# A change to a kernel

A Trainium2 kernel in raw Bass. Each change is traced through the code before it is run; then its result is given, and at the end why.

## The inputs

From the reference program:

~~~python
D_MODEL = 1024
BATCH = 1
SEQ = 512
DEPTH = 1
CTX_LEN = 256
GRID_W = 64
RET_W = D_MODEL // 2
RET_HEADS = 4
RET_HEAD_DIM = RET_W // RET_HEADS
FOURIER_W = D_MODEL - RET_W
FOURIER_GROUPS = 4
FOURIER_GROUP_DIM = FOURIER_W // FOURIER_GROUPS
MIX_W = RET_W + FOURIER_W
IN_W = 4 * RET_W + FOURIER_W
D_FF = ((8 * D_MODEL // 3 + 127) // 128) * 128
CONV_WIDTH = 3
CHUNK = 128
ROPE_BASE = 10000.0
NORM_EPS = 1e-6
N_MOD = 6
CONV_WIDTH_2 = D_MODEL // 2
CONV_KERNEL = 31
N_HEADS = 8
HEAD_DIM = 64
ATT_WIDTH = N_HEADS * HEAD_DIM
N_BRANCH = 2
D_FF_2 = -(-8 * D_MODEL // (3 * 256)) * 256
IN_COLS = 2 * CONV_WIDTH_2 + 3 * ATT_WIDTH + N_BRANCH * D_MODEL
Q_BLOCK = 128
EPS = 1e-6
_drawn_inputs = setup_inputs
def setup_inputs(seed=0):
    out = dict(first_inputs(seed))
    for name, value in second_inputs(seed + 1).items():
        if name != "x":
            out[name + "_2"] = value
    return out
def setup_inputs(seed=0):
    import zlib
    import numpy as np
    out = dict(_drawn_inputs(seed))
    spreads = {}
    factors = {'conv_b': 5.012,
     'pre_mix_g_2': 5.974,
     'post_mix_g_2': 6.766,
     'pre_ffn_g_2': 16.84,
     'post_ffn_g_2': 29.122,
     'conv_b_2': 8.0,
     'conv_ln_g_2': 29.369,
     'conv_ln_b_2': 28.141}
    for name, (base, spread) in spreads.items():
        noise = np.random.default_rng([zlib.crc32(name.encode()), seed]).standard_normal(out[name].shape)
        drawn = base * np.exp(spread * noise) if base else spread * noise
        out[name] = __import__('jax').numpy.asarray(drawn.astype(out[name].dtype))
    for name, factor in factors.items():
        out[name] = (out[name] * factor).astype(out[name].dtype)
    return out
~~~

## The kernel

This version passes the check below. Parts that the changes do not touch are left out, as marked.

~~~python
from contextlib import ExitStack
import numpy as np
import concourse.bass as bass
from concourse import mybir
P = 128
D, L, LC = 1024, 512, 256
KT = D // P
TT, TC = L // P, LC // P
HEADS, HD = 4, 128
RET = HEADS * HD
GROUPS = 4
FF = ((8 * D // 3 + 127) // 128) * 128
FT = FF // P
ROW = 64
NH2, HD2 = 8, 64
CW = 512
CT = CW // P
TAPS = 31
# ... lines 19 to 56 left out
def build(nc, weights, ada, x_t, ctx_t, vecs, rope, band, pos, csd, masks, out):
    F, R = mybir.dt.float32, mybir.dt.float32r
    ALU, ACT = mybir.AluOpType, mybir.ActivationFunctionType
    mult, add, sub = ALU.mult, ALU.add, ALU.subtract
    stack = ExitStack()
    with stack:
        KB = 1024
# ... lines 64 to 69 left out
        def over(name, shape, at, dt=F):
            return nc.alloc_sbuf_tensor_at(name, shape, dt, offset=int(at))
        xT = fix("xT", [P, KT, L])
        H0 = base[0]
        hH, hL = fix("hH", [P, KT, L], R), fix("hL", [P, KT, L], R)
# ... lines 75 to 78 left out
        ones = fix("ones", [P, P])
# ... lines 80 to 82 left out
        rstd = fix("rstd", [P, L])
        scratch = fix("scratch", [P, 2, L])
        ada_acc = fix("ada_acc", [P, 2, 256])
        mod0 = fix("mod0", [P, 16, 2])
        mod = fix("mod", [P, 2 * ADA_LATER])
        gm = fix("gm", [P, 2, KT])
# ... lines 89 to 93 left out
        U = base[0]
# ... lines 95 to 97 left out
        qH, qL = over("qH", [P, HEADS, L], U + 32 * KB, R), over("qL", [P, HEADS, L], U + 40 * KB, R)
        ktmp = over("ktmp", [P, 4, L], U + 32 * KB)
        tmp0 = over("tmp0", [P, 4, L], U + 32 * KB)
        kctmp = over("kctmp", [P, 2, 256], U + 40 * KB)
        sH, sL = over("sH", [P, 2, HEADS, P], U + 48 * KB, R), over("sL", [P, 2, HEADS, P], U + 52 * KB, R)
        hcH, hcL = over("hcH", [P, KT, LC], U + 56 * KB, R), over("hcL", [P, KT, LC], U + 64 * KB, R)
        qtmp = over("qtmp", [P, 4, L], U + 56 * KB)
        kcH, kcL = over("kcH", [P, TC, 2, 256], U + 72 * KB, R), over("kcL", [P, TC, 2, 256], U + 76 * KB, R)
        m0row = over("m0row", [2, 16 * P], U + 64 * KB)
# ... lines 107 to 112 stand in the diff
        csdH, csdL = over("csdH", [P, 256], U + 93.5 * KB, R), over("csdL", [P, 256], U + 94.5 * KB, R)
        decay = (over("decay0", [P, BAND], U + 56 * KB), over("decay1", [P, BAND], U + 96 * KB))
        sqacc = over("sqacc", [P, L], U + 99.5 * KB)
        xi = over("xi", [P, 2, L], U + 59.5 * KB)
        aF = over("aF", [P, 2, L], U + 63.5 * KB)
        aH, aL = over("aH", [P, 2, L], U + 67.5 * KB, R), over("aL", [P, 2, L], U + 71.5 * KB, R)
# ... lines 119 to 127 left out
        uT, cacc = over("uT", [P, CT, L], U), over("cacc", [P, CT, L], U + 8 * KB)
        q2H, q2L = over("q2H", [P, 4, L], U + 16 * KB, R), over("q2L", [P, 4, L], U + 24 * KB, R)
        k2H, k2L = over("k2H", [P, 4, L], U + 32 * KB, R), over("k2L", [P, 4, L], U + 40 * KB, R)
        v2H, v2L = over("v2H", [P, TT, CW], U + 48 * KB, R), over("v2L", [P, TT, CW], U + 56 * KB, R)
        gates = over("gates", [P, 16, L], U + 64 * KB)
        mgH, mgL = over("mgH", [P, KT, L], U + 64 * KB, R), over("mgL", [P, KT, L], U + 80 * KB, R)
        spH = (over("spH0", [P, 1280], H0, R), over("spH1", [P, 1280], U + 96 * KB, R))
        spL = (over("spL0", [P, 1280], H0 + 5 * KB, R), over("spL1", [P, 1280], U + 101 * KB, R))
        atH, atL = over("atH", [P, 2, L], H0 + 10 * KB, R), over("atL", [P, 2, L], H0 + 14 * KB, R)
        maskR = over("maskR", [P, 4, P], H0 + 18 * KB, R)
        sptmp = over("sptmp", [P, 2, L], H0 + 20 * KB)
# ... lines 139 to 145 stand in the diff
        class Sems:
            def __getattr__(self, name):
                if name not in sems:
# ... lines 149 to 154 left out
        def v(name, i, n=1):
            return vec[:, VAT[name] + i:VAT[name] + i + n]
# ... lines 157 to 163 left out
        class Chain:
            def __init__(self, eng, sem):
                self.eng, self.sem, self.n, self.extra = eng, sem, 0, None
            def link(self, ins):
                self.n += 1
                ins.then_inc(self.sem, 1)
                self.eng.wait_ge(self.sem, self.n if self.extra is None else self.extra + self.n)
# ... lines 171 to 176 left out
        def _(sp):
            sp.dma_start(vec[:, :], vecs).then_inc(s.vec_in, 16)
            sp.dma_start(ctxT[:, :, :], ctx_t).then_inc(s.ctx_in, 16)
            sp.dma_start(ident2[:, :], masks[0:2, 0, 0:2]).then_inc(s.ident2_in, 16)
            for i in range(ADA_FIRST):
                sp.dma_start(adaf[:, i, :], ada[i]).then_inc(adaf_in[i], 16)
                if i == 1:
                    for j in range(2):
                        half = slice(j * KT // 2, (j + 1) * KT // 2)
                        sp.dma_start(xT[:, half, :], x_t[:, half, :]).then_inc(s.x_in, 16)
# ... lines 187 to 234 left out
            for k in range(KT):
                sp.wait_ge(s.x_new, 3 * KT + k + 1)
                sp.dma_start(out[:, k, :], xT[:, k, :]).then_inc(s.out_done, 16)
            sp.wait_ge(s.out_done, 16 * KT)
        @block.gpsimd
        def _(pool):
            nc.gpsimd.memset(eps[:, :], EPS).then_inc(s.eps_ready, 1)
            nc.gpsimd.memset(ones[:, :], 1.0).then_inc(s.ones_ready, 1)
        @block.scalar
        def _(act):
            A = nc.scalar.activation
            own = Chain(act, s.act_own)
            def split_hi(c, slot, first=False):
# ... lines 248 to 250 left out
                A(WH[:, slot, :], raw[:, slot, :], ACT.Copy).then_inc(s.hi_done, 1)
            def norm_hi(m, tmp, hi, width, mul_s, done_s, shift):
                for k in range(KT):
                    act.wait_ge(mul_s, m * KT + k + 1)
                    A(hi[:, k, :], tmp[:, k % 4, 0:width], ACT.Identity, bias=shift(k)).then_inc(done_s, 1)
            def inverse_root(to, mean_of, scale, ready):
                own.link(A(to, mean_of, ACT.Ln, bias=eps[:, :], scale=scale))
                A(to, to, ACT.Exp, scale=-0.5).then_inc(ready, 1)
            def pin_ln_exp():
                act.preload_act_table_set("natural_log_exp_and_others")
            act.wait_ge(s.vec_in, 16)
            A(csil[:, :, 0], v("c", 0, KT), ACT.Silu).then_inc(s.csil_ready, 1)
            A(csil[:, :, 1], v("cc", 0, KT), ACT.Silu).then_inc(s.csil_ready, 1)
            A(csil2[:, :], v("c2", 0, KT), ACT.Silu).then_inc(s.csil_ready, 1)
# ... lines 265 to 290 stand in the diff
            act.wait_ge(s.lg_ready, 1)
            for d in range(2):
                for h in range(HEADS):
                    A(zeta[:, d, h, :], v("mpos", d * TC, TC), ACT.Exp,
                      scale=lg[:, 0, d * HEADS + h:d * HEADS + h + 1]).then_inc(s.zeta_exp, 1)
# ... lines 296 to 310 stand in the diff
                    act.wait_ge(summed, i - 1)
                A(tmp[0:64, i % 2, :], pb[64:128, :], ACT.Copy)
                A(tmp[64:128, i % 2, :], pb[0:64, :], ACT.Copy).then_inc(swapped, 1)
                act.wait_ge(summed, i + 1)
                A(dst[:, head, :], tmp[:, 2 + i % 2, :], ACT.Copy).then_inc(hi, 1)
            def states_hi(p):
                act.wait_ge(s.state_done, p + 1)
                A(sH[:, :, 2 * p:2 * p + 2, :],
                  bank[3][:, :].rearrange("p (d h e) -> p d h e", d=2, h=2), ACT.Copy).then_inc(s.state_hi, 1)
            for p in range(2):
# ... lines 321 to 325 left out
                for tt in range(TC):
# ... lines 327 to 329 left out
                    A(kcH[:, tt, :, :], kctmp[:, :, :], ACT.Copy).then_inc(s.kc_hi, 1)
                split_hi(2 * p + 2, 0)
                for n in range(2):
                    act.wait_ge(s.mm_done, done(2 * p + 1, n, 3))
                    A(vH[:, 2 * n:2 * n + 2, 256 * p:256 * p + 256],
                      bank[n][:, :].rearrange("p (t e) -> p t e", t=2), ACT.Copy).then_inc(s.v_hi, 1)
                act.wait_ge(s.mm_done, done(2 * p + 1, 2, 3))
                A(vcH[:, :, :], bank[2][:, :].rearrange("p (t e) -> p t e", t=2), ACT.Copy).then_inc(s.vc_hi, 1)
# ... lines 338 to 347 left out
            def token_decays(h):
                if h:
                    act.wait_ge(s.cross_read, h)
                A(xi[:, 0, :], posT[:, :], ACT.Exp, scale=lg[:, 0, h:h + 1]).then_inc(s.xi_ready, 1)
                A(xi[:, 1, :], posT[:, :], ACT.Exp, scale=lg[:, 1, HEADS + h:HEADS + h + 1],
                  bias=lg[:, 2, HEADS + h:HEADS + h + 1]).then_inc(s.xi_ready, 1)
            def o_square(h):
                act.wait_ge(s.o_sum, h + 1)
                A(scratch[:, 1, :], oT[:, h, :], ACT.Square).then_inc(s.osq_ready, 1)
# ... lines 357 to 387 left out
            for g in range(GROUPS + 1):
                for n in range(2):
# ... lines 390 to 395 left out
                    A(fcH[:, g % 2, 2 * n:2 * n + 2, :], bank[n][:, :].rearrange("p (t e) -> p t e", t=2),
                      ACT.Copy).then_inc(s.fc_hi, 1)
                if g:
                    act.wait_ge(s.mm_done, dft_done(g - 1))
                    A(mixH[:, 3 + g, :], bank[4 + (g - 1) % 2][:, :], ACT.Copy).then_inc(s.mix_hi, 1)
            split_hi(C_G, 0)
            for p in range(2):
                split_hi(C_G + p + 1, 1 - p)
                for n in range(2):
# ... lines 405 to 408 left out
                    A(scratch[:, i % 2, :], bank[n][:, :], ACT.Silu).then_inc(s.g_silu, 1)
                    act.wait_ge(s.g_mul, i + 1)
                    A(mixH[:, i, :], scratch[:, i % 2, :], ACT.Copy).then_inc(s.mix_hi, 1)
            def out_squares(m, n, done_at):
# ... lines 413 to 420 left out
                A(to, bank[n % 4][:, :], ACT.Square).then_inc(s.ysq_ready, 1)
            def out_root(m):
                act.wait_ge(s.ystat_done, m + 1)
# ... lines 424 to 431 left out
            def down_square(m, c0, skip):
                pin_ln_exp()
                for p in range(4):
                    for j in range(3):
                        if 3 * p + j != skip:
                            split_hi(c0 + 3 * p + j + 1, (3 * p + j + 1) % 2)
                    for n in range(2):
# ... lines 439 to 445 stand in the diff
            def next_norm(m):
                squares_of_x(m)
# ... lines 448 to 450 left out
                norm_hi(m, tmp1, hH, L, s.norm_mul, s.h_hi, lambda k: mod[:, at + k:at + k + 1])
# ... lines 452 to 455 left out
            with act.Fori(0, FT // 2) as i:
                for j in range(2):
                    for x, tmp in enumerate((tA, tB)):
# ... lines 459 to 461 left out
                        A(tmp[:, j, :], bank[2 * j + x][:, :], ACT.Identity, bias=vec[:, bass.ds(2 * i + b, 1)],
                          scale=vec[:, bass.ds(2 * i + w, 1)]).then_inc(s.conv_mid, 1)
                    split_hi(2 * i + (C_UP + j + 2), j)
                    act.wait_ge(s.bank_free, 4 * i + (B_UP + 2 * j + 1))
                    A(tA[:, j, :], tA[:, j, :], ACT.Silu).then_inc(s.ffn_silu, 1)
                    act.wait_ge(s.ffn_mul, 2 * i + j + 1)
                    A(GH[:, bass.ds(2 * i + j, 1), :], tB[:, j:j + 1, :], ACT.Copy).then_inc(s.ffn_hi, 1)
            down_square(1, C_DOWN, 0)
            next_norm(2)
            for i in range(4):
# ... lines 472 to 475 left out
                else:
                    act.wait_ge(s.h_lo, 3 * KT)
                A(scratch[:, i % 2, :], bank[2 * (i % 2) + 1][:, :], ACT.Sigmoid).then_inc(s.u_sig, 1)
            for c0, ready in ((C_K2, s.k2_hi), (C_V2, s.v2_hi), (C_Q2, s.q2_hi)):
                for i in range(4):
# ... lines 481 to 484 left out
                    if c0 == C_K2:
                        A(k2H[:, i, :], bank[i][:, :], ACT.Copy).then_inc(ready, 1)
                    elif c0 == C_V2:
                        A(v2H[:, 2 * n:2 * n + 2, 256 * (i // 2):256 * (i // 2) + 256],
                          bank[i][:, :].rearrange("p (t e) -> p t e", t=2), ACT.Copy).then_inc(ready, 1)
                    else:
                        A(q2H[:, i, :], bank[i][:, :], ACT.Copy, scale=HD2 ** -0.5).then_inc(ready, 1)
            for p in range(8):
                split_hi(C_GATES + p + 1, (p + 1) % 2)
                for n in range(2):
# ... lines 495 to 500 stand in the diff
            for i in range(4 * NH2 + 4):
                k = i - 4
                z, sp_, w = bank[Z_BANKS[i % 6]], sptmp[:, i % 2, 0:P * (i % 4 + 1)], P * (i % 4 + 1)
                if i < 4 * NH2:
# ... lines 505 to 515 left out
                if i < 4 * NH2:
                    act.wait_ge(s.sp_abs, i + 1)
                    A(sp_, sp_, ACT.Exp, scale=-1.0).then_inc(s.sp_exp, 1)
                if k >= 0:
                    act.wait_ge(s.at_exp, k + 1)
                    if k >= 2:
                        act.wait_ge(s.pv2_done, k - 1)
                    A(atH[:, k % 2, 0:w], atF[:, k % 2, 0:w], ACT.Copy).then_inc(s.at_hi, 1)
# ... lines 524 to 540 stand in the diff
                    act.wait_ge(s.mg_sum, n + 1)
                    A(mgH[:, n, :], scratch[:, 0, :], ACT.Copy).then_inc(s.mg_hi, 1)
            out_norm_square(2, C_O)
            next_norm(3)
            act.preload_act_table(ACT.Silu)
            with act.Fori(0, FT // 2) as i:
                for j in range(2):
                    split_hi(2 * i + (C_UP2 + j + 1), 1 - j)
                    act.wait_ge(s.mm_done, 32 * i + done(C_UP2 + j, 0, 2))
                    A(tA[:, j, :], bank[2 * j][:, :], ACT.Silu).then_inc(s.ffn2_silu, 1)
                    act.wait_ge(s.bank_free, 4 * i + (B_UP2 + 2 * j + 2))
                    A(GH[:, bass.ds(2 * i + j, 1), :], tB[:, j:j + 1, :], ACT.Copy).then_inc(s.ffn2_hi, 1)
            down_square(3, C_DOWN2, 11)
        @block.vector
        def _(dve):
            V = nc.vector
            TT_, TS, STT = V.tensor_tensor, V.tensor_scalar, V.scalar_tensor_tensor
            own = Chain(dve, s.dve_own)
            def split_lo(c, slot):
                dve.wait_ge(s.hi_done, c + 1)
                TT_(WL[:, slot, :], raw[:, slot, :], WH[:, slot, :], sub).then_inc(s.lo_done, 1)
# ... lines 562 to 578 left out
                    ada_half_job(a, slot, half, c_col)
            ada_next = [0]
            def ada_now():
# ... lines 582 to 593 stand in the diff
                        dve.wait_ge(hi_s, m * KT + q + 1)
                        STT(lo[:, q, :], tmp[:, q % 4, 0:width], shift(q), hi[:, q, :], add, sub).then_inc(lo_s, 1)
            dve.wait_ge(s.vec_in, 16)
# ... lines 597 to 602 stand in the diff
            TS(lg[:, 2, :], lg[:, 0, :], float(L + 1), None, mult).then_inc(s.lg_ready, 1)
            dve.wait_ge(s.csil_ready, 3)
            for i in range(FT // 2):
                own.link(V.tensor_copy(csil_up[:, i, :], csil[:, :, 0] if JOBS_UP + i < 16 else csil2[:, :]))
            dve.wait_ge(s.zeta_exp, 2 * HEADS)
            own.link(TS(zeta[:, :, :, :], zeta[:, :, :, :], HD ** -0.5, None, mult))
            dve.wait_ge(s.csd_hi, 1)
            TT_(csdL[:, :], csd_in[:, :], csdH[:, :], sub).then_inc(s.csd_lo, 1)
            split_lo(0, 0)
            dve.wait_ge(s.mod0_done, 4)
            for j in range(2):
                b3 = bank[4][:, 0:32].rearrange("p (n j) -> p n j", j=2)
# ... lines 615 to 628 stand in the diff
                    dve.wait_ge(s.rope_in, 16)
                dve.wait_ge(swapped, i + 1)
                TT_(tmp[:, 2 + i % 2, :], pb[:, :], ropeT[:, 0, :], mult)
                own.link(TT_(tmp[:, i % 2, :], tmp[:, i % 2, :], ropeT[:, 1, :], mult))
                TT_(tmp[:, 2 + i % 2, :], tmp[:, 2 + i % 2, :], tmp[:, i % 2, :], add).then_inc(summed, 1)
                dve.wait_ge(hi_s, i + 1)
                TT_(lo[:, head, :], tmp[:, 2 + i % 2, :], hi[:, head, :], sub).then_inc(lo_s, 1)
            def states_lo(p):
                dve.wait_ge(s.state_hi, p + 1)
                TT_(sL[:, :, 2 * p:2 * p + 2, :], bank[3][:, :].rearrange("p (d h e) -> p d h e", d=2, h=2),
                    sH[:, :, 2 * p:2 * p + 2, :], sub).then_inc(s.state_lo, 1)
            for p in range(2):
# ... lines 641 to 646 left out
                for tt in range(TC):
# ... lines 648 to 656 left out
                    TT_(kcL[:, tt, :, :], kctmp[:, :, :], kcH[:, tt, :, :], sub).then_inc(s.kc_lo, 1)
                ada_now()
                split_lo(2 * p + 2, 0)
                for n in range(2):
                    dve.wait_ge(s.v_hi, 2 * p + n + 1)
                    TT_(vL[:, 2 * n:2 * n + 2, 256 * p:256 * p + 256],
                        bank[n][:, :].rearrange("p (t e) -> p t e", t=2),
                        vH[:, 2 * n:2 * n + 2, 256 * p:256 * p + 256], sub).then_inc(s.v_lo, 1)
# ... lines 665 to 804 left out
            def modulation(summed, a, b, read):
                dve.wait_ge(s.ada_summed, summed)
                bias = v("b_ada", 16 + a, b - a) if b <= 32 else v("b_ada2", a - 32, b - a)
# ... lines 808 to 813 left out
            with dve.Fori(0, FT // 2) as i:
                own.enter(i, 2 * (2 + 3))
                for j in range(2):
# ... lines 817 to 825 left out
                    for x, (t, b, w) in enumerate(views):
                        STT(t[:, :, 0:ROW - 1], b[:, :, 1:ROW], vec[:, bass.ds(2 * i + w + 4 * FT, 1)],
                            t[:, :, 0:ROW - 1], mult, add).then_inc(s.bank_free, 1)
# ... lines 829 to 831 left out
                    TT_(tB[:, j, :], tA[:, j, :], tB[:, j, :], mult).then_inc(s.ffn_mul, 1)
# ... lines 833 to 842 left out
            for i in range(4):
                split_lo(C_U + i + 1, (i + 1) % 2)
                dve.wait_ge(s.u_sig, i + 1)
                TT_(uT[:, i, :], bank[2 * (i % 2)][:, :], scratch[:, i % 2, :], mult).then_inc(s.bank_free, 2)
# ... lines 847 to 850 left out
            conv_n = [0]
            def conv_taps(count):
                for _ in range(count):
                    o = conv_n[0]
                    if o == TAPS * CT:
                        return
                    conv_n[0] += 1
                    shift, k = divmod(o, CT)
                    w = v("cw2", (TAPS - 1 - shift) * CT + k)
                    if shift == 0:
                        dve.wait_ge(s.bank_free, B_K2)
                        TS(cacc[:, k, :], uT[:, k, :], w, v("cb2", k), mult, add).then_inc(s.conv_tap, 1)
                    else:
                        dve.wait_ge(s.conv_tap, o - 3)
                        STT(cacc[:, k, shift:L], uT[:, k, 0:L - shift], w, cacc[:, k, shift:L], mult, add)\
                            .then_inc(s.conv_tap, 1)
            for c0, ready in ((C_K2, s.k2_hi), (C_V2, s.v2_hi), (C_Q2, s.q2_hi)):
                for i in range(4):
# ... lines 869 to 875 stand in the diff
                    elif c0 == C_V2:
                        at = slice(256 * (i // 2), 256 * (i // 2) + 256)
                        ins = TT_(v2L[:, 2 * n:2 * n + 2, at], bank[i][:, :].rearrange("p (t e) -> p t e", t=2),
                                  v2H[:, 2 * n:2 * n + 2, at], sub)
                    else:
                        ins = STT(q2L[:, i, :], bank[i][:, :], HD2 ** -0.5, q2H[:, i, :], mult, sub)
# ... lines 882 to 888 stand in the diff
                    w = P * (k % 4 + 1)
                    dve.wait_ge(s.sp_ln, k + 1)
                    if k >= 2:
                        dve.wait_ge(s.sp_lo, k - 1)
                    STT(spF[:, k % 2, 0:w], bank[Z_BANKS[k % 6]][:, 0:w], 0.0, sptmp[:, k % 2, 0:w], ALU.max, add)\
# ... lines 894 to 903 left out
                if 0 <= i - 4 < 4 * NH2:
# ... lines 905 to 907 left out
                    TT_(atL[:, k % 2, 0:w], atF[:, k % 2, 0:w], atH[:, k % 2, 0:w], sub).then_inc(s.at_lo, 1)
                if i >= 9 and i % 4 == 1:
                    h = (i - 9) // 4
                    r = 64 * (h % 2)
                    dve.wait_ge(s.pv2_done, 4 * h + 4)
                    V.tensor_copy(q2H[r:r + 64, h // 2, :], bank[4 + h % 2][r:r + 64, :]).then_inc(s.o2_hi, 1)
# ... lines 914 to 929 stand in the diff
                    n = 2 * p + x
                    dve.wait_ge(s.mm_done, done(C_MERGE + p, x, 2))
                    if n:
                        dve.wait_ge(s.mg_lo, n)
                    TT_(scratch[:, 0, :], gates[:, n, :], bank[2 * x][:, :], mult)
                    TT_(scratch[:, 1, :], gates[:, 8 + n, :], bank[2 * x + 1][:, :], mult).then_inc(s.bank_free, 2)
                    dve.wait_ge(s.bank_free, B_MERGE + 2 * (n + 1))
                    TT_(scratch[:, 0, :], scratch[:, 0, :], scratch[:, 1, :], add).then_inc(s.mg_sum, 1)
                    dve.wait_ge(s.mg_hi, n + 1)
                    TT_(mgL[:, n, :], scratch[:, 0, :], mgH[:, n, :], sub).then_inc(s.mg_lo, 1)
            out_phase(2, C_O, B_O)
            with dve.Fori(0, FT // 2) as i:
                for j in range(2):
# ... lines 943 to 945 left out
                    TT_(tB[:, j, :], tA[:, j, :], bank[2 * j + 1][:, :], mult).then_inc(s.bank_free, 2)
# ... lines 947 to 951 left out
        def _(pe):
            mm = nc.tensor.matmul
# ... lines 954 to 961 left out
            def project(o, slot, n, src_h, src_l, ks, start=True, stop=True, ready=None):
                for x, (kb, k) in enumerate(ks):
                    if ready is not None:
                        pe.wait_ge(ready[0], ready[1] + k + 1)
# ... lines 966 to 970 left out
            def ada_sum(a, slot, col):
                pe.wait_ge(s.ada_read, 2 * a + 2)
                for j in range(2):
                    ins = mm(bank[7][:, col(j)], ada_acc[:, slot, P * j:P * j + P], ones[:, 0:1], start=True, stop=True,
                             skip_group_check=True)
                ins.then_inc(s.ada_summed, 1)
            def ada_now():
                a = ada_next[0] - 1
                ada_next[0] += 1
                if a < 0:
                    return
# ... lines 982 to 994 stand in the diff
                if q == 0:
                    pe.wait_ge(s.ident2_in, 16)
                for j in range(4):
                    t = 4 * q + j
                    ins = mm(bank[4][:, 2 * t:2 * t + 2], m0row[:, P * t:P * t + P], ident2[:, :], start=True,
                             stop=True, skip_group_check=True)
                ins.then_inc(s.mod0_done, 1)
            for c in range(ADA_FIRST):
                pe.wait_ge(adaf_in[c], 16)
                for k in range(KT):
# ... lines 1005 to 1013 stand in the diff
            have(0)
            for p in range(2):
                slot, c = 0, 2 * p
                have(c)
                for n in range(2):
                    if p:
                        pe.wait_ge(s.v_lo, n + 1)
                    project(bank[n][:, :], slot, n, hH, hL, ALL, ready=(s.h_lo, 0))\
# ... lines 1022 to 1035 left out
                for tt in range(TC):
# ... lines 1037 to 1042 left out
                    for k in range(KT):
                        pe.wait_ge(s.hc_lo, k + 1)
# ... lines 1045 to 1111 left out
            for p in range(2):
                have(C_F + p)
                for n in range(2):
# ... lines 1115 to 1118 left out
                    project(bank[2 + n][:, :], p, n, hH, hL, ALL).then_inc(s.mm_done, step(n, 2))
# ... lines 1120 to 1152 left out
            for p in range(2):
                have(C_G + p)
                for n in range(2):
# ... lines 1156 to 1159 left out
                    project(bank[n][:, :], p, n, hH, hL, ALL).then_inc(s.mm_done, step(n, 2))
                ada_now()
            def out_stat(m):
                pe.wait_ge(s.ysq_used, 6 * m + 6)
                mm(bank[4][:, :], ones[:, :], sqacc[:, :], start=True, stop=False)
                pe.wait_ge(s.ysq_ready, (m + 1) * KT)
# ... lines 1166 to 1172 stand in the diff
                pe.wait_ge(s.bank_free, t - 3)
            def out_phase(m, c0, free0, src_h, src_l, ready, jobs=0):
                for p in range(4):
# ... lines 1176 to 1189 left out
            def down_phase(m, c0, free0, ready):
                for p in range(4):
                    for j in range(3):
# ... lines 1193 to 1195 left out
                        for n in range(2):
# ... lines 1197 to 1199 left out
                            ins = project(bank[t % 4][:, :], c % 2, n, GH, GL, ks, j == 0, j == 2,
                                          ready=(ready, 0) if p == 0 and n == 0 else None)
# ... lines 1202 to 1214 left out
            with pe.Fori(0, FT // 2) as i:
                for j in range(2):
                    have(2 * i + (C_UP + j))
                    for x in range(2):
                        pe.wait_ge(s.bank_free, 4 * i + (B_UP + 2 * j + x - 3))
                        if j == 0 and x == 0:
                            project(bank[0][:, :], 0, 0, hH, hL, ALL, ready=(s.h_lo, KT)).then_inc(s.mm_done, 1)
                        else:
                            project(bank[2 * j + x][:, :], j, x, hH, hL, ALL).then_inc(s.mm_done, step(x, 2))
# ... lines 1224 to 1227 left out
            for i in range(4):
                have(C_U + i)
                for x in range(2):
                    free(B_U + 2 * i + x)
                    project(bank[2 * (i % 2) + x][:, :], i % 2, x, hH, hL, ALL,
                            ready=(s.h_lo, 2 * KT) if i == x == 0 else None).then_inc(s.mm_done, step(x, 2))
                a = JOBS_DOWN + 11 + i
                ada_sum(a, (a + 1) % 2, lambda jj: slice(2 * a + jj, 2 * a + jj + 1))
            for c0, free0 in ((C_K2, B_K2), (C_V2, B_V2), (C_Q2, B_Q2)):
                for i in range(4):
# ... lines 1238 to 1248 left out
                    else:
                        ins = project(bank[i][:, :], c % 2, n, hH, hL, ALL)
                    ins.then_inc(s.mm_done, step(n, 2))
            for i in range(16):
                if i % 2 == 0:
                    have(C_GATES + i // 2)
                if i < 4:
                    free(B_MERGE + i)
# ... lines 1257 to 1264 stand in the diff
                    j, w = 3 - x, P * (x + 1)
                    r = slice(64 * (h % 2), 64 * (h % 2) + 64)
# ... lines 1267 to 1287 left out
                if i >= 5:
# ... lines 1289 to 1291 left out
                    if x == 0 and h >= 2:
                        pe.wait_ge(s.o2_lo, h - 1)
                    hs = slice(P * (h // 2), P * (h // 2) + P)
# ... lines 1295 to 1310 stand in the diff
                have(C_MERGE + p)
                for x in range(2):
                    for y in range(2):
                        free(B_MERGE + 4 * p + 2 * x + y) if 4 * p + 2 * x + y >= 4 else None
                        src = (cH, cL) if y == 0 else (q2H, q2L)
                        ins = project(bank[2 * x + y][:, :], p % 2, x, *src, [(4 * y + k, k) for k in range(4)])
                    ins.then_inc(s.mm_done, step(x, 2))
            out_phase(2, C_O, B_O, mgH, mgL, (s.mg_lo, 0))
            with pe.Fori(0, FT // 2) as i:
                for j in range(2):
                    have(2 * i + (C_UP2 + j))
                    for x in range(2):
                        pe.wait_ge(s.bank_free, 4 * i + (B_UP2 + 2 * j + x - 3))
                        project(bank[2 * j + x][:, :], j, x, hH, hL, ALL,
                                ready=(s.h_lo, 3 * KT) if j == x == 0 else None).then_inc(s.mm_done, step(x, 2))
# ... lines 1326 to 1329 left out
def col(i, width=P):
# ... lines 1331 to 1412 left out
~~~

## The check

Each version is built for the chip and then run in the instruction-level simulator with its race detector on. The run must end, and the outputs must be finite and agree with the reference within bounds. A version can fail by a data race, a semaphore race, a deadlock, NaN or inf, wrong values, a read of memory that it has not written, or a refusal by the build. The simulator fills memory that was never written with NaN and refuses most reads of bytes that still belong to an earlier tile.

## Change 1, to the kernel above

~~~diff
--- before.py
+++ after.py
@@ -107,6 +107,8 @@
         csd_in = over("csd_in", [P, 256], U + 72 * KB)
         ctxT = over("ctxT", [P, KT, LC], U + 76 * KB)
         vcH, vcL = over("vcH", [P, TC, 256], U + 80 * KB, R), over("vcL", [P, TC, 256], U + 82 * KB, R)
+        csqacc = over("csqacc", [P, LC], U + 96 * KB)
+        crstd = over("crstd", [P, LC], U + 97 * KB)
         ropeT = over("ropeT", [P, 2, L], U + 84 * KB)
         bandT = over("bandT", [P, BAND], U + 88 * KB)
         posT = over("posT", [P, L], U + 91.5 * KB)
@@ -139,7 +141,8 @@
         spF = over("spF", [P, 2, L], H0 + 24 * KB)
         atF = over("atF", [P, 2, L], H0 + 28 * KB)
         mask_in = over("mask_in", [P, 4, P], H0 + 28 * KB)
-        cH, cL = over("cH", [P, CT, L], H0, R), over("cL", [P, CT, L], H0 + 8 * KB, R)
+        lnsq = over("lnsq", [P, CT, L], U + 96 * KB)
+        cH, cL = over("cH", [P, CT, L], U, R), over("cL", [P, CT, L], U + 8 * KB, R)
         assert U + 106 * KB <= nc.sbuf_usable_end, (U, nc.sbuf_usable_end)
         bank = [stack.enter_context(nc.psum_tensor(f"bank{i}", [P, 512], F)) for i in range(8)]
         sems = {}
@@ -265,26 +268,27 @@
             pin_ln_exp()
             act.wait_ge(s.ctx_in, 16)
             for k in range(KT):
-                if k >= 2:
-                    act.wait_ge(s.csq_used, k - 1)
-                A(scratch[:, k % 2, 0:LC], ctxT[:, k, :], ACT.Square).then_inc(s.csq_ready, 1)
+                if k >= 3:
+                    act.wait_ge(s.csq_used, k - 2)
+                A(scratch[:, k % 2, 0:LC] if k else csqacc[:, :], ctxT[:, k, :], ACT.Square).then_inc(s.csq_ready, 1)
+            act.wait_ge(s.x_in, 32)
+            for k in range(KT):
+                if k == 1:
+                    act.wait_ge(s.csq_used, KT - 1)
+                if k >= 3:
+                    act.wait_ge(s.xsq0_used, k - 2)
+                A(scratch[:, k % 2, :] if k else sqacc[:, :], xT[:, k, :], ACT.Square).then_inc(s.xsq0_ready, 1)
             def squares_of_x(m):
                 for k in range(KT):
-                    if m == 0:
-                        act.wait_ge(s.x_in, 32)
-                        if k < 2:
-                            act.wait_ge(s.csq_used, KT)
+                    act.wait_ge(s.x_new, (m - 1) * KT + k + 1)
+                    if k < 2:
+                        act.wait_ge(s.ystat_done, m)
                     else:
-                        act.wait_ge(s.x_new, (m - 1) * KT + k + 1)
-                        if k < 2:
-                            act.wait_ge(s.ystat_done, m)
-                    if k >= 2:
-                        act.wait_ge(s.xsq_used, m * KT + k - 1)
+                        act.wait_ge(s.xsq_used, (m - 1) * KT + k - 1)
                     A(scratch[:, k % 2, :], xT[:, k, :], ACT.Square).then_inc(s.xsq_ready, 1)
-            squares_of_x(0)
-            act.wait_ge(s.csq_used, KT)
+            act.wait_ge(s.cstat_done, 1)
             act.wait_ge(s.eps_ready, 1)
-            inverse_root(rstd[:, 0:LC], bank[6][:, 0:LC], 1.0 / D, s.croot_ready)
+            inverse_root(crstd[:, :], bank[6][:, 0:LC], 1.0 / D, s.croot_ready)
             act.wait_ge(s.lg_abs, 1)
             own.link(A(lg[:, 1, :], lg[:, 1, :], ACT.Exp))
             A(lg[:, 1, :], lg[:, 1, :], ACT.Ln, bias=1.0).then_inc(s.lg_ln, 1)
@@ -296,15 +300,15 @@
             act.wait_ge(s.csd_in, 16)
             A(csdH[:, :], csd_in[:, :], ACT.Copy).then_inc(s.csd_hi, 1)
             split_hi(0, 0, True)
+            act.wait_ge(s.xstat_done, 1)
+            inverse_root(rstd[:, :], bank[5][:, :], 1.0 / D, s.xroot_ready)
             for q in range(4):
                 act.wait_ge(s.mod0_sum, 2 * q + 2)
                 A(m0row[:, 4 * P * q:4 * P * (q + 1)], bank[q][0:2, :], ACT.Copy).then_inc(s.mod0_row, 1)
             act.wait_ge(s.mod0_ready, 2)
+            norm_hi(0, tmp0, hH, L, s.norm_mul, s.h_hi, lambda k: mod0[:, k, 0:1])
             norm_hi(0, tmp0, hcH, LC, s.cnorm_mul, s.hc_hi, lambda k: mod0[:, k, 1:2])
-            act.wait_ge(s.cnorm_mul, KT)
-            act.wait_ge(s.xsq_used, KT)
-            inverse_root(rstd[:, :], bank[5][:, :], 1.0 / D, s.xroot_ready)
-            norm_hi(0, tmp0, hH, L, s.norm_mul, s.h_hi, lambda k: mod0[:, k, 0:1])
+            act.wait_ge(s.hc_lo, KT)
             def rope_tile(i, tmp, pb, dst, head, done, swapped, summed, hi):
                 act.wait_ge(s.mm_done, done)
                 if i >= 2:
@@ -439,7 +443,7 @@
                         out_squares(m, 2 * p + n, done(c0 + 3 * p + 2, n, 2))
                 out_root(m)
             def x_root(m):
-                act.wait_ge(s.xsq_used, (m + 1) * KT)
+                act.wait_ge(s.xsq_used, m * KT)
                 if m:
                     act.wait_ge(s.x_new, m * KT)
                 inverse_root(rstd[:, :], bank[5][:, :], 1.0 / D, s.xroot_ready)
@@ -495,6 +499,18 @@
                     i = 2 * p + n
                     act.wait_ge(s.mm_done, done(C_GATES + p, n, 2))
                     A(gates[:, i, :], bank[i % 4][:, :], ACT.Sigmoid).then_inc(s.gate_sig, 1)
+                if p == 6:
+                    for k in range(CT):
+                        act.wait_ge(s.ln_center, k + 1)
+                        A(lnsq[:, k, :], cacc[:, k, :], ACT.Square).then_inc(s.lnsq_ready, 1)
+            pin_ln_exp()
+            act.wait_ge(s.lnvar_done, 1)
+            inverse_root(rstd[:, :], bank[5][:, :], 1.0 / CW, s.lnroot_ready)
+            act.preload_act_table(ACT.Silu)
+            for k in range(CT):
+                act.wait_ge(s.ln_mul, k + 1)
+                own.link(A(cacc[:, k, :], cacc[:, k, :], ACT.Silu, scale=v("lng", k), bias=v("lnb", k)))
+                A(cH[:, k, :], cacc[:, k, :], ACT.Copy).then_inc(s.c_hi, 1)
             pin_ln_exp()
             act.wait_ge(s.mask_in, 16)
             A(maskR[:, :, :], mask_in[:, :, :], ACT.Copy).then_inc(s.mask_ready, 1)
@@ -524,17 +540,6 @@
                 if i < 4 * NH2:
                     act.wait_ge(s.sp_exp, i + 1)
                     A(sp_, sp_, ACT.Ln, bias=1.0).then_inc(s.sp_ln, 1)
-            for k in range(CT):
-                act.wait_ge(s.ln_center, k + 1)
-                if k >= 2:
-                    act.wait_ge(s.lnsq_used, k - 1)
-                A(scratch[:, k % 2, :], cacc[:, k, :], ACT.Square).then_inc(s.lnsq_ready, 1)
-            act.wait_ge(s.lnvar_done, 1)
-            inverse_root(rstd[:, :], bank[5][:, :], 1.0 / CW, s.lnroot_ready)
-            for k in range(CT):
-                act.wait_ge(s.ln_mul, k + 1)
-                own.link(A(cacc[:, k, :], cacc[:, k, :], ACT.Silu, scale=v("lng", k), bias=v("lnb", k)))
-                A(cH[:, k, :], cacc[:, k, :], ACT.Copy).then_inc(s.c_hi, 1)
             for p in range(4):
                 split_hi(C_MERGE + p + 1, (p + 1) % 2)
                 for n in (2 * p, 2 * p + 1):
@@ -582,12 +587,12 @@
                 a = ada_next[0]
                 ada_next[0] += 1
                 ada_job(a, a % 2, (lambda k: csil[:, k, 0:1]) if a < 16 else (lambda k: csil2[:, k:k + 1]), a < 2)
-            def norm_lo(m, tmp, src, width, hi, lo, shift, gain, mul_s, hi_s, lo_s):
+            def norm_lo(m, tmp, src, width, hi, lo, shift, gain, mul_s, hi_s, lo_s, root=rstd):
                 for k in range(KT + 2):
                     if k < KT:
                         if k >= 4:
                             dve.wait_ge(lo_s, m * KT + k - 3)
-                        STT(tmp[:, k % 4, 0:width], src[:, k, :], gain(k), rstd[:, 0:width], mult, mult)\
+                        STT(tmp[:, k % 4, 0:width], src[:, k, :], gain(k), root[:, 0:width], mult, mult)\
                             .then_inc(mul_s, 1)
                     if k >= 2:
                         q = k - 2
@@ -597,6 +602,12 @@
             dec = v("dec", 0, 2 * HEADS)
             STT(lg[:, 1, :], dec, -1.0, dec, mult, ALU.min).then_inc(s.lg_abs, 1)
             own.link(TS(lg[:, 0, :], dec, 0.0, None, ALU.min))
+            for acc, width, ready, used in ((csqacc, LC, s.csq_ready, s.csq_used), (sqacc, L, s.xsq0_ready, s.xsq0_used)):
+                for k in range(1, KT):
+                    dve.wait_ge(ready, k + 1)
+                    if k > 1:
+                        dve.wait_ge(used, k - 1)
+                    TT_(acc[:, :], acc[:, :], scratch[:, k % 2, 0:width], add).then_inc(used, 1)
             dve.wait_ge(s.lg_ln, 1)
             own.link(TT_(lg[:, 0, :], lg[:, 0, :], lg[:, 1, :], sub))
             TS(lg[:, 1, :], lg[:, 0, :], -1.0, None, mult)
@@ -615,14 +626,14 @@
                 own.link(TT_(mod0[:, :, j], b3[:, :, j], v("b_ada", 0, 16), add))
                 STT(gm[:, j, :], mod0[:, 8:16, j], 1.0, v("g0", 0, KT), add, mult).then_inc(s.mod0_ready, 1)
             dve.wait_ge(s.mod0_ready, 2)
-            dve.wait_ge(s.croot_ready, 1)
-            dve.wait_ge(s.xsq_used, KT)
-            norm_lo(0, tmp0, ctxT, LC, hcH, hcL, lambda k: mod0[:, k, 1:2], lambda k: gm[:, 1, k:k + 1],
-                    s.cnorm_mul, s.hc_hi, s.hc_lo)
-            dve.wait_ge(s.hc_lo, KT)
             dve.wait_ge(s.xroot_ready, 1)
             norm_lo(0, tmp0, xT, L, hH, hL, lambda k: mod0[:, k, 0:1], lambda k: gm[:, 0, k:k + 1],
                     s.norm_mul, s.h_hi, s.h_lo)
+            dve.wait_ge(s.h_lo, KT)
+            dve.wait_ge(s.croot_ready, 1)
+            norm_lo(0, tmp0, ctxT, LC, hcH, hcL, lambda k: mod0[:, k, 1:2], lambda k: gm[:, 1, k:k + 1],
+                    s.cnorm_mul, s.hc_hi, s.hc_lo, crstd)
+            dve.wait_ge(s.hc_lo, KT)
             def rope_tile(i, tmp, pb, hi, lo, head, done_at, swapped, summed, hi_s, lo_s):
                 dve.wait_ge(s.mm_done, done_at)
                 if i == 0:
@@ -869,7 +880,7 @@
                     c, n = c0 + i // 2, i % 2
                     if n == 0:
                         split_lo(c + 1, (c + 1) % 2)
-                        conv_taps(9)
+                        conv_taps(10)
                     dve.wait_ge(ready, i + 1)
                     if c0 == C_K2:
                         ins = TT_(k2L[:, i, :], bank[i][:, :], k2H[:, i, :], sub)
@@ -882,7 +893,19 @@
                     ins.then_inc(s.bank_free, 1)
             for p in range(8):
                 split_lo(C_GATES + p + 1, (p + 1) % 2)
-                conv_taps(9)
+                conv_taps(11)
+                if p == 6:
+                    assert conv_n[0] == TAPS * CT
+                    dve.wait_ge(s.lnsum_done, 1)
+                    own.link(TS(rstd[:, :], bank[6][:, :], 1.0 / CW, None, mult))
+                    for k in range(CT):
+                        TT_(cacc[:, k, :], cacc[:, k, :], rstd[:, :], sub).then_inc(s.ln_center, 1)
+            dve.wait_ge(s.lnroot_ready, 1)
+            for k in range(CT):
+                TT_(cacc[:, k, :], cacc[:, k, :], rstd[:, :], mult).then_inc(s.ln_mul, 1)
+            for k in range(CT):
+                dve.wait_ge(s.c_hi, k + 1)
+                TT_(cL[:, k, :], cacc[:, k, :], cH[:, k, :], sub).then_inc(s.c_lo, 1)
             for i in range(4 * NH2 + 6):
                 if 0 <= i - 1 < 4 * NH2:
                     k = i - 1
@@ -914,16 +937,6 @@
                     dve.wait_ge(s.o2_hi, h + 1)
                     TT_(q2L[r:r + 64, h // 2, :], bank[4 + h % 2][r:r + 64, :], q2H[r:r + 64, h // 2, :], sub)\
                         .then_inc(s.o2_lo, 1)
-            dve.wait_ge(s.lnsum_done, 1)
-            own.link(TS(rstd[:, :], bank[6][:, :], 1.0 / CW, None, mult))
-            for k in range(CT):
-                TT_(cacc[:, k, :], cacc[:, k, :], rstd[:, :], sub).then_inc(s.ln_center, 1)
-            dve.wait_ge(s.lnroot_ready, 1)
-            for k in range(CT):
-                TT_(cacc[:, k, :], cacc[:, k, :], rstd[:, :], mult).then_inc(s.ln_mul, 1)
-            for k in range(CT):
-                dve.wait_ge(s.c_hi, k + 1)
-                TT_(cL[:, k, :], cacc[:, k, :], cH[:, k, :], sub).then_inc(s.c_lo, 1)
             for p in range(4):
                 split_lo(C_MERGE + p + 1, (p + 1) % 2)
                 for x in range(2):
@@ -982,13 +995,7 @@
                 if a == 9:
                     pe.wait_ge(s.mod_read, 1)
                 ada_sum(a, a % 2, lambda j: slice(2 * a + j, 2 * a + j + 1))
-            def stat(b, src, width, ready, count, done_s, n, of, final):
-                pe.wait_ge(ready, count)
-                ins = mm(bank[b][:, 0:width], ones[:, :], src, start=(n == 0), stop=(n == of - 1))
-                ins.then_inc(final if n == of - 1 and final is not None else done_s, 1)
             pe.wait_ge(s.ones_ready, 1)
-            for k in range(KT):
-                stat(6, scratch[:, k % 2, 0:LC], LC, s.csq_ready, k + 1, s.csq_used, k, KT, None)
             pe.wait_ge(s.csil_ready, 2)
             def mod0_turn(q):
                 pe.wait_ge(s.mod0_row, q + 1)
@@ -1005,9 +1012,12 @@
                     ins = mm(bank[c // 2][0:2, 256 * (c % 2):256 * (c % 2) + 256], csil[:, k, :],
                              adaf[:, c, 256 * k:256 * k + 256], start=(k == 0), stop=(k == KT - 1))
                 ins.then_inc(s.mod0_sum, 1)
-                if c == 3:
-                    for k in range(KT):
-                        stat(5, scratch[:, k % 2, :], L, s.xsq_ready, k + 1, s.xsq_used, k, KT, None)
+                if c == 0:
+                    pe.wait_ge(s.csq_used, KT - 1)
+                    mm(bank[6][:, 0:LC], ones[:, :], csqacc[:, :], start=True, stop=True).then_inc(s.cstat_done, 1)
+                if c == 2:
+                    pe.wait_ge(s.xsq0_used, KT - 1)
+                    mm(bank[5][:, :], ones[:, :], sqacc[:, :], start=True, stop=True).then_inc(s.xstat_done, 1)
                 if c >= 3 and c % 2:
                     mod0_turn(c // 2 - 1)
             mod0_turn(3)
@@ -1166,7 +1176,7 @@
                 mm(bank[4][:, :], ones[:, :], scratch[:, 1, :], start=False, stop=True).then_inc(s.ystat_done, 1)
             def x_stats(m):
                 for k in range(KT):
-                    pe.wait_ge(s.xsq_ready, m * KT + k + 1)
+                    pe.wait_ge(s.xsq_ready, (m - 1) * KT + k + 1)
                     mm(bank[5][:, :], ones[:, :], scratch[:, k % 2, :], start=(k == 0), stop=(k == KT - 1))\
                         .then_inc(s.xsq_used, 1)
             def free(t):
@@ -1257,8 +1267,20 @@
                 else:
                     pe.wait_ge(s.gate_sig, i - 3)
                 project(bank[i % 4][:, :], (i // 2) % 2, i % 2, hH, hL, ALL).then_inc(s.mm_done, step(i % 2, 2))
+                if i == 12:
+                    pe.wait_ge(s.conv_tap, TAPS * CT)
+                    for k in range(CT):
+                        ins = mm(bank[6][:, :], ones[:, :], cacc[:, k, :], start=(k == 0), stop=(k == CT - 1))
+                    ins.then_inc(s.lnsum_done, 1)
+                if i == 14:
+                    for k in range(CT):
+                        pe.wait_ge(s.lnsq_ready, k + 1)
+                        ins = mm(bank[5][:, :], ones[:, :], lnsq[:, k, :], start=(k == 0), stop=(k == CT - 1))
+                    ins.then_inc(s.lnvar_done, 1)
             pe.wait_ge(s.mask_ready, 1)
             pe.wait_ge(s.bank_free, B_MERGE)
+            pe.wait_ge(s.ln_center, 1)
+            pe.wait_ge(s.lnroot_ready, 1)
             for i in range(4 * NH2 + 5):
                 if i < 4 * NH2:
                     h, x = divmod(i, 4)
@@ -1295,16 +1317,6 @@
                     w = P * (x + 1)
                     mm3(bank[4 + h % 2][:, L - w:L], v2H[:, 3 - x, hs], v2L[:, 3 - x, hs], atH[:, k % 2, 0:w],
                         atL[:, k % 2, 0:w], x == 0, x == 3, True).then_inc(s.pv2_done, 1)
-            pe.wait_ge(s.conv_tap, TAPS * CT)
-            for k in range(CT):
-                ins = mm(bank[6][:, :], ones[:, :], cacc[:, k, :], start=(k == 0), stop=(k == CT - 1))
-            ins.then_inc(s.lnsum_done, 1)
-            for k in range(CT):
-                pe.wait_ge(s.lnsq_ready, k + 1)
-                if k == 0:
-                    pe.wait_ge(s.o2_lo, NH2)
-                mm(bank[5][:, :], ones[:, :], scratch[:, k % 2, :], start=(k == 0), stop=(k == CT - 1))\
-                    .then_inc(s.lnsq_used if k < CT - 1 else s.lnvar_done, 1)
             pe.wait_ge(s.at_exp, 4 * NH2)
             pe.wait_ge(s.c_lo, CT)
             for p in range(4):
~~~

### Trace

1. Hunks in order.
 - Buffers: new csqacc and crstd at U+96 and U+97 KB; new lnsq at U+96 KB. cH and cL move from H0 to U and U+8 KB.
 - ACT head: first squares go to csqacc and sqacc; new semaphores xsq0_ready, xsq0_used, cstat_done, xstat_done. The context root goes to crstd, the x root comes before mod0 rows, and h is normalised before hc.
 - xsq counters drop by one KT, on ACT (squares_of_x, x_root) and PE (x_stats).
 - ACT gates: lnsq squares at p == 6, and layer norm before attention; the old block after attention is removed.
 - DVE: norm_lo takes `root`; accumulate loops are added; the norm order is swapped; conv_taps counts become 10 and 11; layer norm moves before attention.
 - PE: stat matmuls become single ones into banks 6 and 5; lnsum runs at i == 12, lnvar at i == 14. Two waits are added before attention, and the old block before the merge is removed.

2. Buffer overlaps. csqacc is 96–97 KB, crstd 97–98, sqacc 99.5–101.5: disjoint. decay1 also starts at U+96. ACT passes `act.wait_ge(s.cstat_done, 1)` and `act.wait_ge(s.hc_lo, KT)` before going on, so csqacc and crstd are finished with for anything ACT leads to. Where adaf and the raw weights lie is in left-out lines.

3. Head squares. Is scratch reused too early? k=0 writes csqacc, k=1 scratch slot 1, k=2 slot 0. k=3 waits csq_used >= 1, which is the add of k=1 from slot 1. k=7 waits 5, the add of k=5. For x, k=1 waits csq_used >= 7, the full count of adds for k=1..7; k=3 then waits xsq0_used >= 1. DVE at k>1 waits used >= k-1, so the read-modify-write of the accumulator is ordered on its own engine. PE waits 7 before each single matmul. The reuse is closed by these counts.

4. Head cycle check. PE c=0 needs csq_used 7, from ACT and DVE only. c=2 needs xsq0_used 7, likewise. At c=3 PE enters mod0_turn(0), waiting on mod0_row 1; ACT first waits xstat_done, issued at c=2. DVE reaches `lg_ln` after both add loops; ACT's cstat wait follows all its squares. No cycle appears.

5. Norm order. DVE does x, waits `dve.wait_ge(s.h_lo, KT)`, then writes tmp0 for the context. h_lo 8 follows h_hi 8, so ACT's tmp0 reads are over. ACT's norm_hi calls are in the same order. xroot_ready and croot_ready are each waited before rstd or crstd is read. The new reads have a writer.

6. xsq counts. m=1 now waits x_stats at k+1, squares at xsq_used k-1, and x_root at 8. Counts start at zero because m=0 uses xsq0. m=3 gives 16+k+1. These agree with each other.

7. Conv count. Six calls of 10 make 60; p=0..5 of 11 make 66; 126 covers 31*4 = 124. At p == 6 the assert holds.

8. Layer norm cycle. PE at i=12 waits conv_tap 124, issued by DVE p=5. DVE p=6 does split_lo(C_GATES+7) first, then waits lnsum_done. ACT p=6 splits, does both sigmoids, then waits ln_center. PE i=14 needs weights C_GATES+7, already split, then lnsq_ready. ACT's p=7 sigmoids follow. No engine waits on a later item.

9. Layer norm data. Centring writes cacc after lnsum_done, so PE's reads are over. lnroot_ready follows lnvar_done, then lnsq_ready 4 and ln_center 4, so rstd may be overwritten and the multiply sees centred values. cL[k] occupies exactly cacc[k]'s bytes (both U+8 KB). `TT_(cL[:, k, :], cacc[:, k, :], cH[:, k, :], sub)` waits c_hi k+1, after ACT's last read of cacc[k], and it is same-element in place on fp32, where the Trainium skill gives tensor_tensor no two-port mode. cH overlays uT, last read before conv_tap 124. lnsq overlays spH1; ACT passes lnvar_done before attention. Closed.

10. Banks 5 and 6. Attention's Z_BANKS and pv2 must not start while the norm reads them. `pe.wait_ge(s.ln_center, 1)` follows the linked TS that read bank 6; `lnroot_ready` follows the linked Ln that read bank 5. Both closed.

11. The removed PE block carried conv_tap, lnsq_ready and, at k == 0, `pe.wait_ge(s.o2_lo, NH2)`. Does the merge still have an order after the attention outputs? The merge reads `src = (cH, cL) if y == 0 else (q2H, q2L)`. q2H and q2L are rewritten by DVE: `V.tensor_copy(q2H[r:r + 64, h // 2, :], ...)` with o2_hi, then the TT_ into q2L with o2_lo.
 - Before the change, o2_lo 8 was waited directly; c_lo 4 also implied it, since DVE made cL after its attention loop, behind lnvar_done.
 - After the change, cL is made before the attention loop. `pe.wait_ge(s.c_lo, CT)` is already met when attention begins.

12. Remaining waits at the merge. The count 32 that `pe.wait_ge(s.at_exp, 4 * NH2)` waits for is reached before PV of the last tile, so it does not cover the DVE copy. have(C_MERGE) concerns weight chunk C_MERGE, whose split_lo DVE issued at gates p=7, before attention; have's body is left out. The free wait applies only from index 4. Inside attention, `if x == 0 and h >= 2: pe.wait_ge(s.o2_lo, h - 1)` reaches h=7, that is o2_lo >= 6, so heads 0–5 are covered.
 - Heads 6 and 7 fill q2H/q2L[:, 3, :]. For h=7 DVE runs at i = 9+28 = 37, after pv2_done 32, which is PE's last attention matmul.
 - PE then goes straight to p=0, x=0: y=0 over cH, then y=1 with k=0..3; k=3 reads q2H/q2L[:, 3, :]. No wait orders it after o2_hi 8 or o2_lo 7 and 8.
 - The project call passes no `ready`, so that argument adds none. ACT between DVE and PE gives nothing either: the mg steps come later.

13. Weighing. The front of the kernel and the moved layer norm close. The lost o2_lo wait leaves PE's merge reads of q2H and q2L slot 3 unordered with DVE's writes on every schedule. With a race detector on, a report is expected there before any comparison of values; stale operands would otherwise give wrong values. The forecast is a data race.

Verdict before the run: it fails with a data race (chance of passing: 4 in 100).

### Result

The version failed with a data race.

~~~text
RaceCondition: Single-core race (core 0)
READ(q2H_124) without proper synchronization with prior op WRITE(q2H_124) which is DVE instruction #1130, but this READ is only synchronized with DVE instructions through #1129.
Prior Instruction I-4102 : DVE TensorCopy wait:S[pv2_done]>=32 out=[dt.float32r@q2H_124_set+132608:[[2048, 64], [1, 512]]] in=[dt.float32@bank5_set+32768:[[512, 64], [1, 512]]]  update:S[o2_hi]++1
Current Instruction I-8368 :  PE Matmult out=[dt.float32@bank1_set:[[512, 128], [1, 512]]] in=[dt.float32r@q2H_124_set+1536:[[2048, 128], [1, 512]], dt.float32r@WH_53_set+1792:[[4096, 128], [1, 128]]] start_tensor_calc=False stop_tensor_calc=False tile_size=(128, 128) tile_position=(0, 0) 
~~~

## Trying a fix

Step 12 found this: `q2H_124_set+132608` is 64*2048+1536, slot 3 from partition 64, head 7's copy from bank5 behind `pv2_done` 32. DVE #1130 is that copy; the PE matmul at `+1536` reads slot 3 knowing DVE only through #1129. PE needs `o2_lo` 8.

~~~diff
--- before.py
+++ after.py
@@ -1320,4 +1320,5 @@
             pe.wait_ge(s.at_exp, 4 * NH2)
             pe.wait_ge(s.c_lo, CT)
+            pe.wait_ge(s.o2_lo, NH2)
             for p in range(4):
                 have(C_MERGE + p)
~~~

DVE raises `o2_lo` once per head, after that head's `o2_hi`, so a count of 8 orders both `q2H` and `q2L` before every merge matmul. No cycle arises: head 7 needs only `pv2_done` 32, which PE has issued before it waits, and DVE's own copy. The layer norm stays ahead of attention. The remaining risk is a later fault, in the merge or an overlay placed by a left-out line, that this race hid; it weighs lightly. Chance of passing: 88 in 100.

The patched version passed the check.

The pass confirms that `o2_lo` 8 orders the merge after the attention outputs, and that the outputs, with the layer norm ahead of attention, agree within bounds; the patched version was not run on a chip. It cures the fault with more order than needed: the first `(cH, cL)` matmuls also wait, though they read neither `q2H` nor `q2L`. The wait could stand before the first `y == 1` projection. No hunk is proven alone.

## Why change 1 failed

The deciding rule is the Trainium skill's architecture overview: engines run in parallel, ordered only by semaphores, and unsynced access to the same memory is a real hazard. Before the change at least two waits protected the merge: the removed block's `pe.wait_ge(s.o2_lo, NH2)`, and `pe.wait_ge(s.c_lo, CT)`, since cL was made after DVE's attention loop. A chip could read head 7's old queries in place of its outputs; not run.

The trace in hindsight. The forecast was right. Steps 11 and 12 decided it: the lost `o2_lo` wait, and c_lo no longer implying it.

Step 12 is false in "No wait orders it after o2_hi 8 or o2_lo 7 and 8" as to 7. Head 6 runs on DVE at i = 33, before the last atL at i = 35. The message has PE synchronised through the DVE instruction just before head 7's copy, so o2_lo 7 is covered; likely by an at_lo wait in left-out lines. Step 13 is false in the same way where it leaves all of slot 3 unordered: of the DVE writes to slot 3, only head 7's race.

Step 11 is false in "already met when attention begins" for PE: its entry waits are mask_ready, bank_free, ln_center 1 and lnroot_ready, none of which implies c_lo 4.

The report settles have's body in step 12: it gave PE no order after head 7's copy. In the patched version's run the checker found no fault in the buffers of step 2.

To carry over. When a block moves, list for each wait it carried, and each semaphore it produced, which later reads and writes relied on them. A wait such as c_lo can lose the ordering it implied while its line stays unchanged.
